# Spreading the norm and retention factors across partitions with split f32r matmuls, and staging the identity for it

A Trainium2 kernel in raw Bass, reviewed for correctness before it was run.

## The reference

~~~python
import math
import jax, jax.numpy as jnp
from jax import lax
import numpy as np
D_MODEL = 1024
BATCH = 1
SEQ = 512
DEPTH = 2
EPS = 1e-6
D_FF = 2816
RET_HEADS = 4
RET_DK = 128
RET_DV = 256
RET_QK = RET_HEADS * RET_DK
RET_V = RET_HEADS * RET_DV
RET_CHUNK = 128
ROPE_BASE = 10000.0
DIL_CONFIGS = ((128, 1), (512, 4), (2048, 16))
DIL_HEADS_PER_GROUP = 4
DIL_HEADS = DIL_HEADS_PER_GROUP * len(DIL_CONFIGS)
DIL_DH = 128
DIL_WIDTH = DIL_HEADS * DIL_DH
DIL_OUT = DIL_HEADS_PER_GROUP * DIL_DH
N_BUCKETS = 32
MAX_DISTANCE = 1024
NEG = -1e30
IN_SIZES = (RET_QK, RET_QK, RET_V, RET_V, DIL_WIDTH, DIL_WIDTH, DIL_WIDTH, D_MODEL, D_MODEL)
IN_WIDTH = sum(IN_SIZES)
IN_SPLITS = tuple(int(s) for s in np.cumsum(IN_SIZES)[:-1])
kernel_name = "hybrid_retention_dilated_macaron_encoder"
def rmsnorm(x, g):
    x32 = x.astype(jnp.float32)
    r = lax.rsqrt(jnp.mean(x32 * x32, axis=-1, keepdims=True) + EPS)
    return (x32 * r * g).astype(x.dtype)
def swiglu(h, w_gate, w_up, w_down):
    return (jax.nn.silu(h @ w_gate) * (h @ w_up)) @ w_down
def rope(t, pos):
    half = t.shape[-1] // 2
    inv = ROPE_BASE ** (-jnp.arange(half, dtype=jnp.float32) / half)
    ang = pos[:, None] * inv[None, :]
    cos, sin = jnp.cos(ang), jnp.sin(ang)
    t1, t2 = t[..., :half], t[..., half:]
    return jnp.concatenate([t1 * cos - t2 * sin, t1 * sin + t2 * cos], axis=-1)
def _retention_dir(q, k, v, log_gamma, strict):
    B, H, S, dk = q.shape
    dv = v.shape[-1]
    C = RET_CHUNK
    N = S // C
    qc = q.reshape(B, H, N, C, dk)
    kc = k.reshape(B, H, N, C, dk)
    vc = v.reshape(B, H, N, C, dv)
    idx = jnp.arange(C, dtype=jnp.float32)
    diff = idx[:, None] - idx[None, :]
    mask = (diff > 0) if strict else (diff >= 0)
    lg = log_gamma[:, None, None]
    dmat = jnp.where(mask[None], jnp.exp(lg * jnp.maximum(diff, 0.0)[None]), 0.0)
    scores = jnp.einsum('bhncd,bhnjd->bhncj', qc, kc) * dmat[None, :, None]
    o_inner = jnp.einsum('bhncj,bhnje->bhnce', scores, vc)
    q_decay = jnp.exp(log_gamma[:, None] * (idx + 1.0)[None])
    k_decay = jnp.exp(log_gamma[:, None] * (C - 1.0 - idx)[None])
    chunk_decay = jnp.exp(log_gamma * C)
    def step(state, xs):
        qn, kn, vn = xs
        cross = jnp.einsum('bhcd,bhde->bhce', qn * q_decay[None, :, :, None], state)
        state = state * chunk_decay[None, :, None, None] + jnp.einsum(
            'bhcd,bhce->bhde', kn * k_decay[None, :, :, None], vn)
        return state, cross
    xs = (jnp.moveaxis(qc, 2, 0), jnp.moveaxis(kc, 2, 0), jnp.moveaxis(vc, 2, 0))
    state0 = jnp.zeros((B, H, dk, dv), jnp.float32)
    _, cross = lax.scan(step, state0, xs)
    out = o_inner + jnp.moveaxis(cross, 0, 2)
    return out.reshape(B, H, S, dv)
def retention(q, k, v, g, decay_exp, norm_g):
    B, S, _ = q.shape
    dtype = q.dtype
    pos = jnp.arange(S, dtype=jnp.float32)
    heads = lambda t, d: t.astype(jnp.float32).reshape(B, S, RET_HEADS, d).transpose(0, 2, 1, 3)
    qh = rope(heads(q, RET_DK), pos)
    kh = rope(heads(k, RET_DK), pos) * (RET_DK ** -0.5)
    vh = heads(v, RET_DV)
    log_gamma = jnp.log1p(-jnp.exp2(-decay_exp.astype(jnp.float32)))
    fwd = _retention_dir(qh, kh, vh, log_gamma[0], strict=False)
    flip = lambda t: jnp.flip(t, axis=2)
    bwd = flip(_retention_dir(flip(qh), flip(kh), flip(vh), log_gamma[1], strict=True))
    o = fwd + bwd
    o = o * lax.rsqrt(jnp.mean(o * o, axis=-1, keepdims=True) + EPS)
    o = o.transpose(0, 2, 1, 3).reshape(B, S, RET_V) * norm_g
    return (jax.nn.silu(g.astype(jnp.float32)) * o).astype(dtype)
def t5_bucket(rel):
    nb = N_BUCKETS // 2
    max_exact = nb // 2
    ret = jnp.where(rel > 0, nb, 0)
    n = jnp.abs(rel)
    nf = jnp.maximum(n, 1).astype(jnp.float32)
    large = max_exact + (jnp.log(nf / max_exact) / math.log(MAX_DISTANCE / max_exact)
                         * (nb - max_exact)).astype(jnp.int32)
    large = jnp.minimum(large, nb - 1)
    return ret + jnp.where(n < max_exact, n, large)
def _dilated_group(q, k, v, bias, d, R):
    B, Hg, S, dh = q.shape
    L = S // d
    nb = -(-L // R)
    Lp = nb * R
    def by_residue(t):
        t = t.reshape(B, Hg, L, d, dh).transpose(0, 1, 3, 2, 4)
        return jnp.pad(t, ((0, 0), (0, 0), (0, 0), (0, Lp - L), (0, 0)))
    def windows(t):
        t = jnp.pad(by_residue(t), ((0, 0), (0, 0), (0, 0), (R, R), (0, 0)))
        t = t.reshape(B, Hg, d, nb + 2, R, dh)
        return jnp.concatenate([t[:, :, :, 0:nb], t[:, :, :, 1:nb + 1], t[:, :, :, 2:nb + 2]], axis=-2)
    qs = by_residue(q).reshape(B, Hg, d, nb, R, dh)
    kw = windows(k)
    vw = windows(v).astype(jnp.float32)
    n_i = jnp.arange(nb)[:, None, None]
    a_i = jnp.arange(R)[None, :, None]
    c_i = jnp.arange(3 * R)[None, None, :]
    j_abs = (n_i - 1) * R + c_i
    valid = (j_abs >= 0) & (j_abs < L) & (jnp.abs(c_i - R - a_i) <= R)
    s = jnp.einsum('bhrnid,bhrnjd->bhrnij', qs, kw).astype(jnp.float32) + bias[None, :, None, None]
    s = jnp.where(valid[None, None, None], s, NEG)
    m = jnp.max(s, axis=-1, keepdims=True)
    p = jnp.exp(s - m)
    den = jnp.sum(p, axis=-1)
    o = jnp.einsum('bhrnij,bhrnjd->bhrnid', p, vw) / den[..., None]
    lse = m[..., 0] + jnp.log(den)
    o = o.reshape(B, Hg, d, Lp, dh)[:, :, :, :L].transpose(0, 1, 3, 2, 4).reshape(B, Hg, S, dh)
    lse = lse.reshape(B, Hg, d, Lp)[..., :L].transpose(0, 1, 3, 2).reshape(B, Hg, S)
    return o, lse
def dilated_attention(q, k, v, q_norm, k_norm, rel_bias):
    B, S, _ = q.shape
    dtype = q.dtype
    heads = lambda t: t.reshape(B, S, DIL_HEADS, DIL_DH).transpose(0, 2, 1, 3)
    qh = rmsnorm(heads(q), q_norm) * (DIL_DH ** -0.5)
    kh = rmsnorm(heads(k), k_norm)
    vh = heads(v)
    outs, lses = [], []
    for gi, (window, d) in enumerate(DIL_CONFIGS):
        R = window // (2 * d)
        sl = slice(gi * DIL_HEADS_PER_GROUP, (gi + 1) * DIL_HEADS_PER_GROUP)
        a_i = jnp.arange(R)[:, None]
        c_i = jnp.arange(3 * R)[None, :]
        bucket = t5_bucket((c_i - R - a_i) * d)
        bias = rel_bias[bucket][..., sl].transpose(2, 0, 1).astype(jnp.float32)
        o, lse = _dilated_group(qh[:, sl], kh[:, sl], vh[:, sl], bias, d, R)
        outs.append(o)
        lses.append(lse)
    w = jax.nn.softmax(jnp.stack(lses, axis=0), axis=0)
    out = jnp.sum(w[..., None] * jnp.stack(outs, axis=0), axis=0)
    return out.transpose(0, 2, 1, 3).reshape(B, S, DIL_OUT).astype(dtype)
def setup_inputs(seed: int = 0) -> dict:
    key = jax.random.key(seed)
    ks = jax.random.split(key, 24)
    f32 = jnp.float32
    nrm = lambda k, shape, fan_in: jax.random.normal(k, shape, f32) * (fan_in ** -0.5)
    gain = lambda k, shape: 1.0 + 0.02 * jax.random.normal(k, shape, f32)
    decay_exp = (5.0 + jnp.arange(RET_HEADS, dtype=f32))[None, None, :] + \
        0.25 * jax.random.uniform(ks[9], (DEPTH, 2, RET_HEADS), f32)
    return {
        "x": jax.random.normal(ks[0], (BATCH, SEQ, D_MODEL), f32),
        "rel_bias": 0.2 * jax.random.normal(ks[1], (N_BUCKETS, DIL_HEADS), f32),
        "norm_ffn1": gain(ks[2], (DEPTH, D_MODEL)),
        "ffn1_gate": nrm(ks[3], (DEPTH, D_MODEL, D_FF), D_MODEL),
        "ffn1_up": nrm(ks[4], (DEPTH, D_MODEL, D_FF), D_MODEL),
        "ffn1_down": nrm(ks[5], (DEPTH, D_FF, D_MODEL), D_FF),
        "norm_mix": gain(ks[6], (DEPTH, D_MODEL)),
        "w_in": nrm(ks[7], (DEPTH, D_MODEL, IN_WIDTH), D_MODEL),
        "b_gate": 0.02 * jax.random.normal(ks[8], (DEPTH, 2 * D_MODEL), f32),
        "ret_decay_exp": decay_exp,
        "ret_norm": gain(ks[10], (DEPTH, RET_V)),
        "w_ret_o": nrm(ks[11], (DEPTH, RET_V, D_MODEL), RET_V),
        "dil_q_norm": gain(ks[12], (DEPTH, DIL_DH)),
        "dil_k_norm": gain(ks[13], (DEPTH, DIL_DH)),
        "w_dil_o": nrm(ks[14], (DEPTH, DIL_OUT, D_MODEL), DIL_OUT),
        "w_out": nrm(ks[15], (DEPTH, D_MODEL, D_MODEL), D_MODEL),
        "norm_ffn2": gain(ks[16], (DEPTH, D_MODEL)),
        "ffn2_gate": nrm(ks[17], (DEPTH, D_MODEL, D_FF), D_MODEL),
        "ffn2_up": nrm(ks[18], (DEPTH, D_MODEL, D_FF), D_MODEL),
        "ffn2_down": nrm(ks[19], (DEPTH, D_FF, D_MODEL), D_FF),
    }
def reference(x, rel_bias, norm_ffn1, ffn1_gate, ffn1_up, ffn1_down, norm_mix, w_in,
              b_gate, ret_decay_exp, ret_norm, w_ret_o, dil_q_norm, dil_k_norm, w_dil_o,
              w_out, norm_ffn2, ffn2_gate, ffn2_up, ffn2_down):
    for l in range(DEPTH):
        x = x + 0.5 * swiglu(rmsnorm(x, norm_ffn1[l]), ffn1_gate[l], ffn1_up[l], ffn1_down[l])
        h = rmsnorm(x, norm_mix[l])
        z = h @ w_in[l]
        rq, rk, rv, rg, dq, dk, dv, g_ret, g_dil = jnp.split(z, IN_SPLITS, axis=-1)
        y_ret = retention(rq, rk, rv, rg, ret_decay_exp[l], ret_norm[l]) @ w_ret_o[l]
        y_dil = dilated_attention(dq, dk, dv, dil_q_norm[l], dil_k_norm[l], rel_bias) @ w_dil_o[l]
        gates = jax.nn.sigmoid(jnp.concatenate([g_ret, g_dil], axis=-1) + b_gate[l])
        merged = gates[..., :D_MODEL] * y_ret + gates[..., D_MODEL:] * y_dil
        x = x + merged @ w_out[l]
        x = x + 0.5 * swiglu(rmsnorm(x, norm_ffn2[l]), ffn2_gate[l], ffn2_up[l], ffn2_down[l])
    return x
_drawn_inputs = setup_inputs
def setup_inputs(seed=0):
    import zlib
    import numpy as np
    out = dict(_drawn_inputs(seed))
    spreads = {}
    factors = {'rel_bias': 3.463,
     'norm_ffn1': 3.932,
     'norm_mix': 2.862,
     'b_gate': 8.0,
     'ret_norm': 6.281,
     'dil_q_norm': 8.0,
     'dil_k_norm': 8.0,
     'norm_ffn2': 5.128}
    for name, (base, spread) in spreads.items():
        noise = np.random.default_rng([zlib.crc32(name.encode()), seed]).standard_normal(out[name].shape)
        drawn = base * np.exp(spread * noise) if base else spread * noise
        out[name] = __import__('jax').numpy.asarray(drawn.astype(out[name].dtype))
    for name, factor in factors.items():
        out[name] = (out[name] * factor).astype(out[name].dtype)
    return out
~~~

## The kernel before

This version passed the check below.

Parts that the change does not touch are left out, as marked.

~~~python
import math
from typing import NamedTuple
import numpy as np
import concourse.bass as bass
from concourse import mybir
from contextlib import ExitStack
P = 128
SEQ, D_MODEL, DEPTH, D_FF = 512, 1024, 2, 2816
RET_HEADS, RET_DK, RET_DV = 4, 128, 256
DIL_GROUPS, DIL_HPG, DIL_DH = 3, 4, 128
N_BUCKETS, MAX_DISTANCE, EPS, NEG = 32, 1024, 1e-6, -1e30
KT = D_MODEL // P
NB = SEQ // P
C_RQ, C_RK, C_RV, C_RG = 0, 512, 1024, 2048
C_DQ, C_DK, C_DV, C_GR, C_GD = 3072, 4608, 6144, 7680, 8704
GRP = 256
GROUPS = D_FF // GRP
PLAIN = 3
FAST = GROUPS - PLAIN
PAIRS = FAST // 2
DOWNS = 2 + PAIRS
PIECE, RING, PROD = 1024, 6, 7
ITEMS_PAIR, TILES_PAIR = 2 * PROD + 2, 2 * PROD + 8
PAIR_ITEM, PAIR_TILE = 3 * PLAIN, 4 * PLAIN + 16
FFN_ITEMS, FFN_TILES = PAIR_ITEM + PAIRS * ITEMS_PAIR, PAIR_TILE + PAIRS * TILES_PAIR
TOK = SEQ // 2
S1, S3, N2, S4, A11, A12, A22 = range(7)
PRODUCTS = ((0, A11), (1, S1), (3, S3), (2, N2), (0, A12), (3, A22), (1, S4))
NC, NT, WD = 2 * NB - 1, 2 * NB + 1, 2 * P
NG, GT = 8, SEQ // 8
BIASES, DECAYS = 4 * P, NC * P
PERM = 2 * P + 2 * NB
BIASED = (0, 4, 7, 10, 13)
R_N = (0, 8, 16)
R_BG, R_RN, R_QN, R_KN, ROWS = 24, 40, 48, 49, 50
# ... lines 36 to 41 left out
HEAD_TILES = [2, 4, 4, 2, 4, 4, 4, 4]
MERGE_TILES = [2, 1, 1, 1, 1, 2] + [2, 8, 2, 2, 2] * (KT // 2 - 1) + [8]
MERGE_UNITS = len(MERGE_TILES)
MIX_TILES = HEAD_TILES * RET_HEADS + MERGE_TILES
MIX_UNITS = len(MIX_TILES)
HEAD_BASE, MERGE_BASE = 0, len(HEAD_TILES) * RET_HEADS
QKV_UNITS = [8 * n + i for n in range(RET_HEADS) for i in (1, 2, 4, 5, 6, 7)]
ITEMS_LAYER, TILES_LAYER = 2 * FFN_ITEMS + MIX_UNITS, 2 * FFN_TILES + sum(MIX_TILES)
FIRST_CREDIT = 9
FREE = 1
LO_CREDIT = 2
TOKEN_COLS = (((C_RV, 2, RET_DV), (C_DQ, 1, P)),
              ((C_DK, 1, P), (C_DQ + 4 * P, 1, P), (C_DK + 4 * P, 1, P), (C_DV, 1, P)),
              ((C_DQ + 8 * P, 1, P), (C_DK + 8 * P, 1, P), (C_DV + 4 * P, 1, P), (C_DV + 8 * P, 1, P)))
WIDTHS = (3 * P, 4 * P, 4 * P)
QKV_PARTS = ((0, 0, 5), (0, 5, 8), (1, 0, 4), (1, 4, 8), (2, 0, 4), (2, 4, 8))
QKV_WORDS = [(k1 - k0) * WIDTHS[t] for t, k0, k1 in QKV_PARTS]
QKV_DONE = (6, 16, 24)
QKV_CREDIT = 4
TURNS = ((2, 1), (0, 0), (1, 1), (3, 2), (4, 1), (5, 0))
def unit(layer, fixed, loop=0, loop_units=0, loop_tiles=0):
    def turns(first, last):
        return sum(1 for i in range(first, last) if i % 2 == fixed % 2 and i not in QKV_UNITS)
    return Unit(layer * ITEMS_LAYER + FFN_ITEMS + loop * loop_units + fixed, fixed % 2,
# ... lines 66 to 71 left out
def build(nc, x, rel_bias, rows_t, ffn1_gate, ffn1_up, ffn1_down, w_in,
# ... lines 73 to 75 left out
    ALU, ACT, AX = mybir.AluOpType, mybir.ActivationFunctionType, mybir.AxisListType
    ds = bass.ds
    x_spill = nc.dram_tensor("x_spill", [P, KT, SEQ], fp32, kind="Internal").ap()
    bias_diag = nc.dram_tensor("bias_diag", [DIL_GROUPS * DIL_HPG, NT * WD], fp32, kind="Internal")
    bias_full = nc.dram_tensor("bias_full", [P, DIL_HPG, BIASES], fp32, kind="Internal").ap()
    v_rows = nc.dram_tensor("v_rows", [P, NB, P], fp32, kind="Internal").ap()
    decay_diag = nc.dram_tensor("decay_diag", [DEPTH * RET_HEADS * NC, WD], fp32, kind="Internal")
    decay_full = nc.dram_tensor("decay_full", [P, DEPTH * RET_HEADS, NC, P], fp32, kind="Internal").ap()
# ... lines 84 to 89 left out
    with ctx:
        def sb(name, shape, dt=fp32):
            return ctx.enter_context(nc.sbuf_tensor(name, shape, dt))
        def sem(name):
            return ctx.enter_context(nc.semaphore(name))
# ... lines 95 to 114 left out
        order = lambda t: t.rearrange("p (d k) -> p d k", d=2)
        st = small(0, 16).rearrange("p (d s k) -> p d s k", d=2, s=2)
        st_flat = small(0, 16).rearrange("p (d n) -> p d n", d=2)
        neg_max = order(small(16, 8))
        sp_x = small(24, 64)
        other = small(88, 16).rearrange("p (d k s) -> p d k s", d=2, s=2)
        e_x = small(104, 16).rearrange("p (s d k) -> p s d k", s=2, d=2)
        w_x = small(120, 16).rearrange("p (s d k) -> p s d k", s=2, d=2)
        top, den, rden, coef = (order(small(136 + 8 * k, 8)) for k in range(4))
        ident = sb("ident", [P, P])
        ones = sb("ones", [P, 2])
        eps_c = sb("eps_c", [P, 1])
        params = sb("params", [P, DEPTH * ROWS])
        pars = [params[:, ROWS * l:ROWS * (l + 1)] for l in range(DEPTH)]
        gqs = sb("gqs", [P, DEPTH])
        work = sb("work", [P, 16, SEQ])
        flat = work[:, :, :].rearrange("p t n -> p (t n)")
        def tiny(name, n=NB):
            return sb(name, [P, n])
        n_var, n_seed, n_a, n_b, r_col = (tiny(f"n_{k}") for k in ("var", "seed", "a", "b", "r"))
        t_var, t_seed, t_a, t_b, t_r = (tiny(f"t_{k}") for k in ("var", "seed", "a", "b", "r"))
        NQ = 2 * DIL_GROUPS * NB
        qk_ss, rqk = tiny("q_ss", NQ), tiny("q_rqk", NQ)
        q_raw, q_var, q_seed, q_a, q_b, q_y, r6, rr6 = (work[:, 15, NQ * k:NQ * (k + 1)] for k in range(8))
        relb = sb("relb", [N_BUCKETS + 1, 12])
        d_e, d_y, d_w, d_ln, d_d, d_s, d_s2, d_p, d_lg, d_m = (
            qk_ss[0:56, 2 * k:2 * k + 2] for k in range(10))
        PB = [ctx.enter_context(nc.psum_tensor(f"proj{i}", [P, SEQ], fp32)) for i in range(4)]
        AB = [ctx.enter_context(nc.psum_tensor(f"acc{i}", [P, SEQ], fp32)) for i in range(4)]
        LAST_BANKS = AB + PB[2:4] + AB[2:4]
# ... lines 145 to 168 left out
        PLAIN_BANKS, PAIR_BANKS = AB + PB[0:2] + AB[0:2], AB + PB[2:4] + AB[0:2]
# ... lines 170 to 183 left out
        sq_out = work[:, 12:14, :]
        ret_og = [work[:, 10, :], work[:, 11, :]]
        ret_sq = [work[:, 9, :], work[:, 14, :]]
        mg_gate, mg_sigm = [work[:, 0:2, :], work[:, 10:12, :]], [work[:, 2:4, :], work[:, 12:14, :]]
        merged_t = work[:, 14, :], work[:, 15, :]
        onehot = [work[0:N_BUCKETS + 1, t, :] for t in (8, 9, 10, 11, 13)]
        bdiag = [raw[0:12, 2, 0:512], raw[0:12, 2, 512:1024], work[0:12, 14, :], work[0:12, 15, :], raw[0:12, 2, 1024:1280]]
        bias_banks = (PB[2], PB[3], AB[1], AB[2], AB[3])
        dist, dneg, dpos = cos_r[0:56, 0:WD], cos_r[0:56, WD:2 * WD], sin_r[0:56, 0:WD]
        ident_in, x_in, ones_set = sem("ident_in"), [sem(f"x_in{i}") for i in range(4)], sem("ones_set")
        bias_in, decay_in, dist_in, params_in, rope_in = (
            sem(k) for k in ("bias_in", "decay_in", "dist_in", "params_in", "rope_in"))
        relb_one = sem("relb_one")
        first_hi = sem("first_hi")
        bias_mm, bias_evicted = sem("bias_mm"), sem("bias_evicted")
        bias_first = sem("bias_first")
        dstep, d_exp, d_log, decay_done = sem("dstep"), sem("d_exp"), sem("d_log"), sem("decay_done")
        bias_out, decay_out, bias_exp, decay_exp = (sem(k) for k in ("bias_out", "decay_out", "bias_exp", "decay_exp"))
        raw_landed = [sem("raw_landed0"), sem("raw_landed1")]
# ... lines 203 to 242 left out
        def _(sp):
# ... lines 244 to 247 left out
            def slot(u, n=2048):
                return raw[:, u.slot:u.slot + 1, 0:n]
            def cols256(u, w, layer, col):
                v = slot(u).rearrange("p o (k c) -> p o k c", c=2 * P)
                load(u, [(v[:, :, k:k + 4, :], w[:, ds(layer, 1), k:k + 4, ds(col, 2 * P)]) for k in (0, 4)])
            def two_cols128(u, w, layer, col0, col1):
                v = slot(u).rearrange("p o (k c) -> p o k c", c=2 * P)
                load(u, [(v[:, :, :, 0:P], w[:, ds(layer, 1), :, ds(col0, P)]),
                         (v[:, :, :, P:2 * P], w[:, ds(layer, 1), :, ds(col1, P)])])
            def cols128(u, w, layer, col, kt):
                v = slot(u, kt * P).rearrange("p o (k c) -> p o k c", c=P)
                load(u, [(v[:, :, k:k + kt // 2, :], w[:, ds(layer, 1), k:k + kt // 2, ds(col, P)]) for k in (0, kt // 2)])
            def qkv_cols(u, layer, n, i):
# ... lines 261 to 264 left out
                for col, blocks, step in TOKEN_COLS[t]:
                    sp.dma_start(v[:, :, :, at:at + blocks * P],
                                 win_v[:, ds(layer, 1), k0:k1, ds(col + n * step, blocks * P)]).then_inc(qkv_landed[i], 16)
                    at += blocks * P
            def gate_up(l, f, which, half, q):
# ... lines 270 to 358 left out
            for c in range(4):
                sp.dma_start(xs[:, 2 * c:2 * c + 2, :], x.rearrange("(k p) n -> p k n", p=P)[:, 2 * c:2 * c + 2, :]).then_inc(x_in[c], 16)
            gate_up(0, 0, 1, 0, 0)
            gate_up(0, 0, 1, 1, 0)
# ... lines 363 to 395 left out
        def _(pool):
# ... lines 397 to 423 left out
            def weight_edges(l, f):
                F4, I0 = 2 * l + f, ffn_item(l, f) + LO_CREDIT + PAIR_ITEM
                def edges(n, item):
# ... lines 427 to 429 left out
                    if n:
                        pool.wait_ge(weights_lo, item + 2)
                        pool.wait_ge(t_ready, 2 * (FAST * F4 + n - 1) + 1)
                    pool.tensor_tensor(t1_sum, b12, b11, ALU.subtract).then_inc(edge_ready, 1)
                    pool.wait_ge(edge_ready, 2 * (FAST * F4 + n) + 1)
                    pool.wait_ge(ffn_landed[1][1], 16 * (q + 1))
                    pool.tensor_tensor(b12, b22, b12, ALU.subtract).then_inc(edge_ready, 1)
                if F4 == 0:
                    pool.wait_ge(decay_out, 16)
# ... lines 439 to 451 left out
        def _(pe):
# ... lines 453 to 458 left out
            def tile_cols(u, bank, t, fresh=None, width=2 * P, between={}):
                tile_of(w_hi[u.slot], w_lo[u.slot], bank, t, fresh, width, between)
            def tile_of(hi, lo, bank, t, fresh=None, width=2 * P, between={}):
                for k in range(KT):
                    for step in between.get(k, ()):
# ... lines 464 to 467 left out
                    last = three(bank[:, :], hi[:, c:c + P], lo[:, c:c + P], h_hi[:, k, :], h_lo[:, k, :], k == 0, k == KT - 1)
                last.then_inc(tiles_done, 1)
            def tile_tokens(u, bank, b, i):
                t, k0, k1 = QKV_PARTS[i]
                w, rows = WIDTHS[t], slice(b * P, (b + 1) * P)
                for k in range(k0, k1):
                    c = (k - k0) * w
                    last = three(bank[:, 0:w], h_hi[:, k, rows], h_lo[:, k, rows],
                                 w_hi[u.slot][:, c:c + w], w_lo[u.slot][:, c:c + w], k == 0, k == KT - 1)
                last.then_inc(tiles_done, 1)
            def norm_sums(N):
                pe.wait_ge(ssq_added, 3 * (N + 1))
                if N == 0:
                    pe.wait_ge(ones_set, 1)
                for b in range(NB):
                    last = pe.matmul(AB[0][:, b:b + 1], ssq[:, b * P:(b + 1) * P], ones[:, 0:1], start=True, stop=True)
                last.then_inc(norm_sum, 1)
            def spread(bank, col):
                for b in range(NB):
                    last = pe.matmul(bank[:, b * P:(b + 1) * P], col(b).to_broadcast([P, P]), ident[:, :],
                                     start=True, stop=True)
                return last
            def norm_spread(N):
                pe.wait_ge(norm_newton, 8 * N + 8)
                if N == 0:
                    pe.wait_ge(ident_in, 16)
                spread(AB[1], lambda b: r_col[:, b:b + 1]).then_inc(norm_bcast, 1)
            def ffn(l, f):
                F4, N, I0 = 2 * l + f, 3 * l + 2 * f, ffn_item(l, f)
                c0, g0 = PLAIN * F4, GROUPS * F4
                def split_done(item):
                    pe.wait_ge(weights_lo, I0 + item + 1 + LO_CREDIT)
                def two_pieces(slot):
                    return ring_hi[:, slot * PIECE:(slot + 2) * PIECE], ring_lo[:, slot * PIECE:(slot + 2) * PIECE]
                def gate(item, slot, q, first=False):
                    split_done(item)
                    for t in (0, 1):
# ... lines 505 to 518 left out
                def down_two(item, e, q, slot):
# ... lines 520 to 530 left out
                    for m in range(KT):
                        if m >= 6:
                            pe.wait_ge(ffn_x, 8 * (DOWNS * F4 + e) + m + 3)
                            first(m)
                        down_part(slot + 2, 1, m, PLAIN_BANKS[m], False, True).then_inc(tiles_done, 1)
                def down_pair(item, i, slot):
                    e, q, F = 2 + i, PLAIN + 2 * i, FAST * F4 + 2 * i + 1
                    first = lambda m: down_part(slot, 0, m, PAIR_BANKS[m], True, False)
                    second = lambda m: down_part(slot + 2, 1, m, PAIR_BANKS[m], False, True).then_inc(tiles_done, 1)
                    split_done(item)
                    pe.wait_ge(hid_lo, 2 * (g0 + q) + 2)
# ... lines 542 to 556 left out
                def product(item, slot, bank, op):
                    split_done(item)
                    for t in (0, 1):
                        for k in range(4):
                            c = slot * PIECE + k * GRP + t * P
                            last = three(bank[:, t * TOK:(t + 1) * TOK], ring_hi[:, c:c + P], ring_lo[:, c:c + P],
                                         op_hi[op][:, k, :], op_lo[op][:, k, :], k == 0, k == 3)
                    last.then_inc(tiles_done, 1)
                def pair(i):
                    I = PAIR_ITEM + ITEMS_PAIR * i
                    for g in (0, 1):
                        F = FAST * F4 + 2 * i + g
# ... lines 569 to 591 left out
                for m in range(KT):
                    bank_free(0, m)
                    down_part(2, 1, m, AB[m % 4], True, True).then_inc(tiles_done, 1)
                gate(5, 4, 2)
                split_done(6)
# ... lines 597 to 603 left out
            def dil_scores(H, i):
# ... lines 605 to 615 left out
                pe.matmul(bank[:, 2 * P:3 * P], xs[:, 2, t], xs[:, 3, t], start=True, stop=True)
                pe.matmul(bank[:, 3 * P:4 * P], xs[:, 4, t], xs[:, 5, t], start=True, stop=True).then_inc(dil_s, 1)
            def dil_move(H, l):
                pe.wait_ge(perm_in, 16 * (l + 1))
                pe.wait_ge(st_spread, H + 1)
                pe.wait_ge(ret_o_read, 4 * H + 4)
                pe.matmul(AB[2][:, 32:64], to_block, sp_x[:, 0:32], start=True, stop=True)
                pe.matmul(AB[2][:, 0:32], to_tile, sp_x[:, 32:64], start=True, stop=True).then_inc(st_moved, 1)
            def dil_turn(H, i):
                pe.wait_ge(dil_p, 8 * H + 2 * i + 2)
# ... lines 626 to 638 left out
            def dil_near(H):
# ... lines 640 to 643 left out
                for i in range(1, NB):
                    for c in (0, 1):
                        last = pe.matmul(o[:, 2 * i - 1:2 * i + 1], dil_v[:, 0, i - 1 + c, :], s_t[i][:, c * P:(c + 1) * P],
                                         start=False, stop=i == NB - 1 and c == 1)
                last.then_inc(dil_pv, 1)
            def ret_scores(H, n, a):
                if a == 0:
# ... lines 651 to 654 left out
                t = slice(a * P, (a + 1) * P)
                three(AB[0][:, :], k_hi[:, t], k_lo[:, t], q_split(y_hi_flat, n), q_split(y_lo_flat, n), True, True).then_inc(ret_s, 1)
            def ret_values(H, n, a):
                if a == 0:
# ... lines 659 to 661 left out
                for e in (0, 1):
                    c = (a % 2) * RET_DV + e * P
                    last = three(AB[2 + e][:, :], ret_v_hi[:, a, e * P:(e + 1) * P], v_lo[a // 2][:, c:c + P],
                                 pt_split(y_hi_flat, n, a), pt_split(y_lo_flat, n, a), a == 0, a == NB - 1)
                last.then_inc(ret_pv, 1)
            def qk_turn(H, i):
                x, bank = TURNS[i]
# ... lines 669 to 680 left out
                for b in range(NB):
                    last = pe.transpose(AB[bank][:, b * P:(b + 1) * P], xs[:, x, b * P:(b + 1) * P], ident[:, :])
                last.then_inc(qk_turned, 1)
            def bank_read(H, g, b):
                pe.wait_ge(qkv_read, 8 * H + 4 * (g - 1) + b + 1 + QKV_CREDIT)
            def heads(l, n, prev, first=None):
                H = 4 * l + n
# ... lines 688 to 757 left out
                for b in range(NB):
                    bank_read(H, 1, b)
                    tile_tokens(u, PB[b], b, 4)
                    if b == 1:
                        pe.wait_ge(ret_sq_added, H + 1)
                        pe.wait_ge(ret_p, 4 * H + 4 + FREE)
                        for c in range(NB):
                            last = pe.matmul(AB[0][:, c:c + 1], ret_sq[0][:, c * P:(c + 1) * P], ones[:, 0:1],
                                             start=True, stop=True)
                        last.then_inc(ret_sum, 1)
                u = at(7)
                begin(u)
                tile_tokens(u, PB[0], 0, 5)
                pe.wait_ge(ret_newton, 8 * H + 8)
                pe.wait_ge(ret_o_read, 4 * H + 4)
                spread(AB[3], lambda b: t_r[:, b:b + 1]).then_inc(ret_bcast, 1)
                qk_turn(H, 0)
                tile_tokens(u, PB[1], 1, 5)
                tile_tokens(u, PB[2], 2, 5)
                qk_turn(H, 1)
                qk_turn(H, 2)
                qk_turn(H, 3)
                tile_tokens(u, PB[3], 3, 5)
            def merge(l):
                def gate(u, M, t, at=None, width=2 * P, between={}):
                    pe.wait_ge(mg_scaled, 2 * M + t + 1)
                    tile_cols(u, PB[t], t if at is None else at, width=width, between=between)
                def branch(u, M, t, k0, k1, col, between={}):
                    pe.wait_ge(mg_y, 2 * M + 2)
                    product(u, PB[2 + t], k0, k1, col, between)
                def product(u, bank, k0, k1, col, between={}):
                    for k in range(k0, k1):
                        for step in between.get(k, ()):
                            step()
                        c = (k - col) * P
                        last = three(bank[:, :], w_hi[u.slot][:, c:c + P], w_lo[u.slot][:, c:c + P],
                                     y_hi[:, k, :], y_lo[:, k, :], k == k0, k == k1 - 1)
                    last.then_inc(tiles_done, 1)
                def gates(u, M):
                    begin(u)
# ... lines 798 to 872 left out
            for c, bank in enumerate(bias_banks):
                w = min(512, NT * WD - 512 * c)
                pe.matmul(bank[0:12, 0:w], relb[:, :], onehot[c][:, 0:w], start=True, stop=True).then_inc(bias_mm, 1)
            for l in range(DEPTH):
                ffn(l, 0)
# ... lines 878 to 883 left out
        def _(act):
# ... lines 885 to 1106 left out
            def heads(l, n, prev, first=None):
                H = 4 * l + n
                at = lambda k: unit(l, HEAD_BASE + k, n, 8, 28)
                T = at(0).tile
# ... lines 1111 to 1143 left out
                for e in (0, 1):
                    act.wait_ge(rope_step, 6 * H + 6)
                    act.wait_ge(rg_scaled, 2 * H + e + 1)
                    act.activation(work[:, 10 + e, :], silu[:, e, :], ACT.Sigmoid).then_inc(rg_sig, 1)
                if prev:
                    dil_out(H - 1, n - 1)
# ... lines 1150 to 1227 left out
                    split(at(5))
                    gate(M0 + 2 * p + 1, 2 * p + 1, 1, 1)
                    if p < KT // 2 - 1:
                        split(at(6))
                    merged_hi(M0 + 2 * p + 1, 1)
                first_split(l, 1)
            act.sem_inc(qkv_read, QKV_CREDIT)
            act.dma_start(d_e[:, :], decay_rows).then_inc(decay_in, 16)
            act.dma_start(params[:, :], rows_t).then_inc(params_in, 16)
            act.dma_start(ident[:, :], c_ident).then_inc(ident_in, 16)
            act.wait_ge(decay_in, 16)
            act.activation(d_y[:, :], d_e[:, :], ACT.Exp, scale=-math.log(2.0)).then_inc(d_exp, 1)
            act.wait_ge(d_exp, 1)
            act.activation(d_w[:, :], d_y[:, :], ACT.Copy, scale=-1.0, bias=1.0).then_inc(d_exp, 1)
            act.wait_ge(d_exp, 2)
            act.activation(d_ln[:, :], d_w[:, :], ACT.Ln).then_inc(d_log, 1)
            act.wait_ge(ffn_landed[0][0], 16)
            act.activation(ring_hi[:, 0:PIECE], raw[:, 0, 0:PIECE], ACT.Copy).then_inc(first_hi, 1)
            act.wait_ge(ffn_landed[0][1], 16)
            act.activation(ring_hi[:, PIECE:2048], raw[:, 0, PIECE:2048], ACT.Copy).then_inc(weights_hi, 1)
            act.wait_ge(params_in, 16)
            for m in range(KT):
                act.wait_ge(x_in[m // 2], 16)
                gained_hi(0, m)
            act.wait_ge(ffn_landed[1][0], 16)
            act.wait_ge(ffn_landed[1][1], 16)
            act.activation(ring_hi[:, 2 * PIECE:4 * PIECE], raw[:, 1, :], ACT.Copy).then_inc(weights_hi, 1)
            for m in range(KT):
                square(m)
            for c in range(1, 5):
                w = min(512, NT * WD - 512 * c)
                act.wait_ge(bias_mm, c + 1)
                act.activation(bdiag[c][:, 0:w], bias_banks[c][0:12, 0:w], ACT.Copy).then_inc(bias_evicted, 1)
            for l in range(DEPTH):
                par, gq = pars[l], gqs[:, l:l + 1]
                ffn(l, 0)
                act.activation(gq, par[:, R_QN:R_QN + 1], ACT.Copy, scale=DIL_DH ** -0.5).then_inc(gq_ready, 1)
# ... lines 1265 to 1276 left out
        def _(dve):
            def split(u, n=2048):
                dve.wait_ge(weights_hi, u.index + 1)
                dve.tensor_tensor(w_lo[u.slot][:, 0:n], raw[:, u.slot, 0:n], w_hi[u.slot][:, 0:n].bitcast(fp32),
                                  ALU.subtract).then_inc(weights_lo, 1)
            def done(tile):
                dve.wait_ge(tiles_done, tile + 1 + FIRST_CREDIT)
            def gained_lo(N, m):
                dve.wait_ge(h_hi_ready, 8 * N + m + 1)
                dve.scalar_tensor_tensor(h_lo[:, m, :], xs[:, m, :], pars[N // 3][:, R_N[N % 3] + m:R_N[N % 3] + m + 1],
                                         h_hi[:, m, :].bitcast(fp32), ALU.mult, ALU.subtract).then_inc(h_lo_ready, 1)
            def rsqrt(y, y0, a, b, var, counter, at):
                def step(i, ins):
                    ins.then_inc(counter, 1)
                    if i < 7:
                        dve.wait_ge(counter, at + i + 1)
                step(0, dve.tensor_scalar(y0.bitcast(mybir.dt.int32), var.bitcast(mybir.dt.int32), -0.5, float(0x5F3759DF), ALU.mult, ALU.add))
                step(1, dve.tensor_tensor(a, y0, y0, ALU.mult))
                step(2, dve.tensor_tensor(b, a, var, ALU.mult))
                step(3, dve.scalar_tensor_tensor(a, b, -10.0 / 3, b, ALU.add, ALU.mult))
                step(4, dve.scalar_tensor_tensor(b, a, 5.0, y0, ALU.add, ALU.mult))
                step(5, dve.scalar_tensor_tensor(a, b, -0.5 * 27 / 512, b, ALU.mult, ALU.mult))
                step(6, dve.tensor_tensor(y0, a, var, ALU.mult))
                step(7, dve.scalar_tensor_tensor(y, y0, 9.0 / 16, b, ALU.add, ALU.mult))
            def add_squares(N):
                dve.wait_ge(x_squared, KT * (N + 1))
                for i, n in enumerate((4, 2)):
                    dve.tensor_tensor(n_sq[:, 0:n, :], n_sq[:, 0:n, :], n_sq[:, n:2 * n, :], ALU.add).then_inc(ssq_added, 1)
                    dve.wait_ge(ssq_added, 3 * N + i + 1)
                dve.tensor_tensor(ssq, n_sq[:, 0, :], n_sq[:, 1, :], ALU.add).then_inc(ssq_added, 1)
            def norm_factor(N):
                dve.wait_ge(norm_sum, N + 1)
                dve.tensor_scalar(n_var[:, :], AB[0][:, 0:NB], 1.0 / D_MODEL, EPS, ALU.mult, ALU.add).then_inc(norm_var, 1)
                dve.wait_ge(norm_var, N + 1)
                rsqrt(*(k[:, :] for k in (r_col, n_seed, n_a, n_b, n_var)), norm_newton, 8 * N)
            def first_split(l, f):
                dve.wait_ge(weights_hi, ffn_item(l, f) + 1)
                dve.tensor_tensor(ring_lo[:, 0:2048], raw[:, 0, :], ring_hi[:, 0:2048].bitcast(fp32), ALU.subtract).then_inc(weights_lo, 1)
            def ffn(l, f, norm_after):
                F4, N, I0, T0 = 2 * l + f, 3 * l + 2 * f, ffn_item(l, f), ffn_tile(l, f)
                c0, g0 = PLAIN * F4, GROUPS * F4
                def lo(item, slot, words, source):
                    dve.wait_ge(weights_hi, I0 + item + 1)
                    c = slice(slot * PIECE, slot * PIECE + words)
                    dve.tensor_tensor(ring_lo[:, c], source, ring_hi[:, c].bitcast(fp32), ALU.subtract).then_inc(weights_lo, 1)
                def gates(q, tile):
                    for t in (0, 1):
# ... lines 1324 to 1328 left out
                def ups(q, tile):
# ... lines 1330 to 1336 left out
                    for t in (0, 1):
                        dve.wait_ge(hid_hi, 2 * (g0 + q) + t + 1)
                        dve.tensor_tensor(y_lo[:, 2 * half + t, :], hidden[:, t, :], y_hi[:, 2 * half + t, :].bitcast(fp32),
                                          ALU.subtract).then_inc(hid_lo, 1)
                def add_down(e, tile, m, banks=AB * 2):
                    done(T0 + tile + m)
                    dve.wait_ge(ffn_x, 8 * (DOWNS * F4 + e) + m + 1)
                    dve.scalar_tensor_tensor(xs[:, m, :], banks[m][:, :], 0.5, xs[:, m, :], ALU.mult, ALU.add).then_inc(ffn_x, 1)
                def operand_lo(n, op):
                    dve.wait_ge(op_hi_ready, 7 * F4 + n + 1)
                    dve.tensor_tensor(op_lo[op], op_src[op], op_hi[op].bitcast(fp32), ALU.subtract).then_inc(op_lo_ready, 1)
                def t2(i, g):
                    dve.wait_ge(edge_ready, 2 * (FAST * F4 + 2 * i + g) + 2)
                    dve.tensor_tensor(t2_sum, t1_sum, b22, ALU.subtract).then_inc(t_ready, 1)
                def t4(i, g):
                    dve.wait_ge(ffn_landed[0][1], 16 * (g0 + PLAIN + 2 * i + g + 1))
# ... lines 1353 to 1356 left out
                def pair(i, last):
                    B, I = PAIR_TILE + TILES_PAIR * i, PAIR_ITEM + ITEMS_PAIR * i
                    G = g0 + PLAIN + 2 * i
                    def sums(g):
                        F = FAST * F4 + 2 * i + g
# ... lines 1362 to 1382 left out
                    def hidden_hi(g):
                        F = FAST * F4 + 2 * i + g
# ... lines 1385 to 1392 left out
                    def hidden_lo(g):
                        F = FAST * F4 + 2 * i + g
# ... lines 1395 to 1397 left out
                    def y_low(g, n):
                        dve.wait_ge(hid_hi, 2 * (G + g) + n + 1)
                        dve.tensor_tensor(y_half(y_lo, g, 1 - n), hidden_half[1 - n], y_half(y_hi, g, 1 - n).bitcast(fp32),
                                          ALU.subtract).then_inc(hid_lo, 1)
                    piece_lo(i, 0, 2)
                    piece_lo(i, 0, 3)
# ... lines 1404 to 1539 left out
            def dil_spread(H, l):
                dve.wait_ge(perm_in, 16 * (l + 1))
                dve.wait_ge(dil_exp, 8 * H + 8)
                dve.tensor_tensor(sp_x.rearrange("p (d k n) -> p d k n", d=2, k=NB),
                                  st_flat.unsqueeze(2).to_broadcast([P, 2, NB, 8]),
                                  row_of.unsqueeze(3).to_broadcast([P, 2, NB, 8]), ALU.mult).then_inc(st_spread, 1)
            def dil_step(H, i, ins):
                ins.then_inc(st_step, 1)
                dve.wait_ge(st_step, 10 * H + i)
            def dil_gather(H):
# ... lines 1550 to 1556 left out
                step(3, dve.tensor_tensor(top, st[:, :, 0, :], other[:, :, :, 0], ALU.max))
                dve.tensor_tensor(e_x[:, 0], st[:, :, 0, :], top, ALU.subtract).then_inc(st_step, 1)
                dve.tensor_tensor(e_x[:, 1], other[:, :, :, 0], top, ALU.subtract).then_inc(st_step, 1)
            def dil_combine(H):
                step = lambda i, ins: dil_step(H, i, ins)
# ... lines 1562 to 1570 left out
            def dil_out(H, j):
                dve.wait_ge(dil_hi, H + 1)
                dve.tensor_tensor(y_lo[:, ds(8 + j, 1), :], AB[3][:, :].unsqueeze(1),
                                  y_hi[:, ds(8 + j, 1), :].bitcast(fp32), ALU.subtract).then_inc(dil_lo, 1)
            def rope(H, i, between=()):
                dve.wait_ge(swapped, 4 * H + 2 * i + 2)
# ... lines 1577 to 1582 left out
            def rope_lo(H, n, i):
                hi, lo = (k_hi, k_lo) if i else (q_split(y_hi_flat, n), q_split(y_lo_flat, n))
                dve.wait_ge(ret_qk_hi, 2 * H + i + 1)
                dve.tensor_tensor(lo, xs[:, 6 + i, :], hi.bitcast(fp32), ALU.subtract).then_inc(ret_qk_lo, 1)
            def ret_decay(H, a):
                dve.wait_ge(ret_s, 4 * H + a + 1)
# ... lines 1589 to 1621 left out
            def scores_lo(H, n, a):
                dve.wait_ge(ret_pt_hi, 4 * H + a + 1)
                dve.tensor_tensor(pt_split(y_lo_flat, n, a), ret_pt[a % 2], pt_split(y_hi_flat, n, a).bitcast(fp32),
                                  ALU.subtract).then_inc(ret_pt_lo, 1)
            def heads(l, n, prev, first=None):
                H = 4 * l + n
                at = lambda k: unit(l, HEAD_BASE + k, n, 8, 28)
                T = at(0).tile
                if first is not None:
                    add_squares(first)
                split(at(1), QKV_WORDS[0])
                if first is not None:
                    norm_factor(first)
                    dve.wait_ge(norm_newton, 8 * first + 8)
                    dve.tensor_copy(r6[:, :].rearrange("p (t b) -> p t b", b=NB),
                                    r_col[:, :].unsqueeze(1).to_broadcast([P, 6, NB])).then_inc(r6_ready, 1)
                    dve.wait_ge(r6_ready, 2 * l + 1)
                    dve.tensor_tensor(rr6[:, :], r6[:, :], r6[:, :], ALU.mult).then_inc(r6_ready, 1)
                    dve.wait_ge(r_ready, first + 1)
                    dve.wait_ge(rope_in, 32 * (l + 1))
                    dve.tensor_tensor(cos_r[:, :], cos_r[:, :], r_b[:, :], ALU.mult).then_inc(rope_tables, 1)
                    dve.tensor_tensor(sin_r[:, :], sin_r[:, :], r_b[:, :], ALU.mult).then_inc(rope_tables, 1)
                    dve.wait_ge(rope_tables, 2 * l + 2)
# ... lines 1645 to 1669 left out
                for a in (0, 2):
                    dve.tensor_tensor(v_lo[a // 2], work[:, a // 2, :],
                                      ret_v_hi[:, a:a + 2, :].rearrange("p b n -> p (b n)").bitcast(fp32),
                                      ALU.subtract).then_inc(ret_v_lo_ready, 1)
                done(T + 11)
                dve.tensor_tensor(silu[:, 1, :], PB[3][:, :], r_b[:, :], ALU.mult).then_inc(rg_scaled, 1)
# ... lines 1676 to 1678 left out
                for e in (0, 1):
                    dve.wait_ge(rg_sig, 2 * H + e + 1)
                    dve.tensor_tensor(silu[:, e, :], silu[:, e, :], work[:, 10 + e, :], ALU.mult).then_inc(silu_ready, 1)
                ret_decay(H, 0)
                scores_lo(H, n, 0)
# ... lines 1684 to 1687 left out
                ret_decay(H, 2)
                scores_lo(H, n, 2)
                ret_decay(H, 3)
                scores_lo(H, n, 3)
                qk_reduce(H, 0)
                split(at(7), QKV_WORDS[5])
                dve.wait_ge(ret_sum, H + 1)
                dve.tensor_scalar(t_var[:, :], AB[0][:, 0:NB], 1.0 / RET_DV, EPS, ALU.mult, ALU.add).then_inc(ret_var, 1)
                dve.wait_ge(ret_var, H + 1)
                rsqrt(*(k[:, :] for k in (t_r, t_seed, t_a, t_b, t_var)), ret_newton, 8 * H)
                qk_reduce(H, 1)
                qk_vars(H, 0, l)
                qk_factors(H, 0)
                split(at(8))
                dve.wait_ge(ret_bcast, H + 1)
                for e in (0, 1):
                    dve.tensor_tensor(ret_og[e], ret_og[e], AB[3][:, :], ALU.mult).then_inc(ret_y, 1)
                for e in (0, 1):
                    dve.wait_ge(ret_y, 4 * H + 1 + e)
                    dve.tensor_tensor(ret_og[e], ret_og[e], silu[:, e, :], ALU.mult).then_inc(ret_y, 1)
                for e in (0, 1):
                    dve.wait_ge(ret_hi, 2 * H + e + 1)
                    dve.tensor_tensor(y_lo[:, ds(2 * n + e, 1), :], ret_og[e].unsqueeze(1),
                                      y_hi[:, ds(2 * n + e, 1), :].bitcast(fp32), ALU.subtract).then_inc(ret_lo, 1)
                qk_vars(H, 1, l)
                qk_factors(H, 1)
            def merge(l):
# ... lines 1715 to 1725 left out
                def merged_lo(M, half):
                    dve.wait_ge(mg_hi_ready, M + 1)
                    dve.tensor_tensor(mg_lo[:, half, :], merged_t[half], mg_hi[:, half, :].bitcast(fp32), ALU.subtract).then_inc(mg_lo_ready, 1)
                def add_out(u, q, m, banks=AB * 2):
                    done(u.tile + m)
# ... lines 1731 to 1733 left out
                T = unit(l, MERGE_BASE).tile
# ... lines 1735 to 1800 left out
            dve.sem_inc(ffn_x, 8)
            dve.memset(ones[:, :], 1.0).then_inc(ones_set, 1)
            dve.memset(relb[N_BUCKETS:N_BUCKETS + 1, :], 1.0).then_inc(relb_one, 1)
            def decay_logs():
# ... lines 1805 to 1870 left out
def token_distances():
    w = np.arange(WD)[None, :] - (P - 1)
    d = (4 * w + (np.arange(NC)[:, None] - 3)).astype(np.float32)
    return np.tile(d, (DEPTH * RET_HEADS, 1))
# ... lines 1875 to 1884 left out
_INS = ["rel_bias", "ffn1_gate", "ffn1_up", "ffn1_down", "w_in", "w_ret_o", "w_dil_o", "w_out",
        "ffn2_gate", "ffn2_up", "ffn2_down"]
_ROWS = ["norm_ffn1", "norm_mix", "norm_ffn2", "b_gate", "ret_norm", "dil_q_norm", "dil_k_norm"]
# ... lines 1888 to 1891 left out
def kernel(**inputs):
# ... lines 1893 to 1902 left out
    args = {k.removeprefix("in_"): nc.dram_tensor(k, a.shape, mybir.dt.from_np(a.dtype), kind="ExternalInput").ap()
            for k, a in arrays.items()}
    out = nc.dram_tensor("out", (D_MODEL, SEQ), mybir.dt.float32, kind="ExternalOutput").ap()
# ... lines 1906 to 1909 left out
~~~

## The change

The per-token reciprocal square roots `r_col` and `t_r` are spread along the free dimension by matmuls against the identity, which used to run in fp32. The change splits each factor into an f32r high half and an f32r remainder on the Vector engine. It then accumulates two f32r matmuls per 128-column block, keeping nearly fp32 accuracy with cheaper passes. The identity becomes an f32r tensor, rounded by the Scalar engine from a staging area in `work`, with an fp32 view kept for the transposes. The Newton counters grow from eight to ten increments per use.

~~~diff
--- before.py
+++ after.py
@@ -120,19 +120,20 @@
         other = small(88, 16).rearrange("p (d k s) -> p d k s", d=2, s=2)
         e_x = small(104, 16).rearrange("p (s d k) -> p s d k", s=2, d=2)
         w_x = small(120, 16).rearrange("p (s d k) -> p s d k", s=2, d=2)
         top, den, rden, coef = (order(small(136 + 8 * k, 8)) for k in range(4))
-        ident = sb("ident", [P, P])
+        ident_r = sb("ident", [P, P], f32r)
+        ident = ident_r[:, :].bitcast(fp32)
         ones = sb("ones", [P, 2])
-        eps_c = sb("eps_c", [P, 1])
         params = sb("params", [P, DEPTH * ROWS])
         pars = [params[:, ROWS * l:ROWS * (l + 1)] for l in range(DEPTH)]
         gqs = sb("gqs", [P, DEPTH])
         work = sb("work", [P, 16, SEQ])
         flat = work[:, :, :].rearrange("p t n -> p (t n)")
         def tiny(name, n=NB):
             return sb(name, [P, n])
         n_var, n_seed, n_a, n_b, r_col = (tiny(f"n_{k}") for k in ("var", "seed", "a", "b", "r"))
+        n_hi, n_lo, t_hi, t_lo = (sb(k, [P, NB], f32r) for k in ("n_hi", "n_lo", "t_hi", "t_lo"))
         t_var, t_seed, t_a, t_b, t_r = (tiny(f"t_{k}") for k in ("var", "seed", "a", "b", "r"))
         NQ = 2 * DIL_GROUPS * NB
         qk_ss, rqk = tiny("q_ss", NQ), tiny("q_rqk", NQ)
         q_raw, q_var, q_seed, q_a, q_b, q_y, r6, rr6 = (work[:, 15, NQ * k:NQ * (k + 1)] for k in range(8))
@@ -189,9 +190,10 @@
         onehot = [work[0:N_BUCKETS + 1, t, :] for t in (8, 9, 10, 11, 13)]
         bdiag = [raw[0:12, 2, 0:512], raw[0:12, 2, 512:1024], work[0:12, 14, :], work[0:12, 15, :], raw[0:12, 2, 1024:1280]]
         bias_banks = (PB[2], PB[3], AB[1], AB[2], AB[3])
         dist, dneg, dpos = cos_r[0:56, 0:WD], cos_r[0:56, WD:2 * WD], sin_r[0:56, 0:WD]
-        ident_in, x_in, ones_set = sem("ident_in"), [sem(f"x_in{i}") for i in range(4)], sem("ones_set")
+        ident_in, ident_set = sem("ident_in"), sem("ident_set")
+        x_in, ones_set = [sem(f"x_in{i}") for i in range(4)], sem("ones_set")
         bias_in, decay_in, dist_in, params_in, rope_in = (
             sem(k) for k in ("bias_in", "decay_in", "dist_in", "params_in", "rope_in"))
         relb_one = sem("relb_one")
         first_hi = sem("first_hi")
@@ -481,18 +483,19 @@
                     pe.wait_ge(ones_set, 1)
                 for b in range(NB):
                     last = pe.matmul(AB[0][:, b:b + 1], ssq[:, b * P:(b + 1) * P], ones[:, 0:1], start=True, stop=True)
                 last.then_inc(norm_sum, 1)
-            def spread(bank, col):
+            def spread(bank, hi, lo):
                 for b in range(NB):
-                    last = pe.matmul(bank[:, b * P:(b + 1) * P], col(b).to_broadcast([P, P]), ident[:, :],
-                                     start=True, stop=True)
+                    o = bank[:, b * P:(b + 1) * P]
+                    pe.matmul(o, hi[:, b:b + 1].to_broadcast([P, P]), ident_r[:, :], start=True, stop=False)
+                    last = pe.matmul(o, lo[:, b:b + 1].to_broadcast([P, P]), ident_r[:, :], start=False, stop=True)
                 return last
             def norm_spread(N):
-                pe.wait_ge(norm_newton, 8 * N + 8)
+                pe.wait_ge(norm_newton, 10 * N + 10)
                 if N == 0:
-                    pe.wait_ge(ident_in, 16)
-                spread(AB[1], lambda b: r_col[:, b:b + 1]).then_inc(norm_bcast, 1)
+                    pe.wait_ge(ident_set, 1)
+                spread(AB[1], n_hi, n_lo).then_inc(norm_bcast, 1)
             def ffn(l, f):
                 F4, N, I0 = 2 * l + f, 3 * l + 2 * f, ffn_item(l, f)
                 c0, g0 = PLAIN * F4, GROUPS * F4
                 def split_done(item):
@@ -767,11 +770,11 @@
                         last.then_inc(ret_sum, 1)
                 u = at(7)
                 begin(u)
                 tile_tokens(u, PB[0], 0, 5)
-                pe.wait_ge(ret_newton, 8 * H + 8)
+                pe.wait_ge(ret_newton, 10 * H + 10)
                 pe.wait_ge(ret_o_read, 4 * H + 4)
-                spread(AB[3], lambda b: t_r[:, b:b + 1]).then_inc(ret_bcast, 1)
+                spread(AB[3], t_hi, t_lo).then_inc(ret_bcast, 1)
                 qk_turn(H, 0)
                 tile_tokens(u, PB[1], 1, 5)
                 tile_tokens(u, PB[2], 2, 5)
                 qk_turn(H, 1)
@@ -1233,15 +1236,17 @@
                 first_split(l, 1)
             act.sem_inc(qkv_read, QKV_CREDIT)
             act.dma_start(d_e[:, :], decay_rows).then_inc(decay_in, 16)
             act.dma_start(params[:, :], rows_t).then_inc(params_in, 16)
-            act.dma_start(ident[:, :], c_ident).then_inc(ident_in, 16)
+            act.dma_start(work[:, 7, 0:P], c_ident).then_inc(ident_in, 16)
             act.wait_ge(decay_in, 16)
             act.activation(d_y[:, :], d_e[:, :], ACT.Exp, scale=-math.log(2.0)).then_inc(d_exp, 1)
             act.wait_ge(d_exp, 1)
             act.activation(d_w[:, :], d_y[:, :], ACT.Copy, scale=-1.0, bias=1.0).then_inc(d_exp, 1)
             act.wait_ge(d_exp, 2)
             act.activation(d_ln[:, :], d_w[:, :], ACT.Ln).then_inc(d_log, 1)
+            act.wait_ge(ident_in, 16)
+            act.activation(ident_r[:, :], work[:, 7, 0:P], ACT.Copy).then_inc(ident_set, 1)
             act.wait_ge(ffn_landed[0][0], 16)
             act.activation(ring_hi[:, 0:PIECE], raw[:, 0, 0:PIECE], ACT.Copy).then_inc(first_hi, 1)
             act.wait_ge(ffn_landed[0][1], 16)
             act.activation(ring_hi[:, PIECE:2048], raw[:, 0, PIECE:2048], ACT.Copy).then_inc(weights_hi, 1)
@@ -1251,8 +1256,9 @@
                 gained_hi(0, m)
             act.wait_ge(ffn_landed[1][0], 16)
             act.wait_ge(ffn_landed[1][1], 16)
             act.activation(ring_hi[:, 2 * PIECE:4 * PIECE], raw[:, 1, :], ACT.Copy).then_inc(weights_hi, 1)
+            act.wait_ge(ident_set, 1)
             for m in range(KT):
                 square(m)
             for c in range(1, 5):
                 w = min(512, NT * WD - 512 * c)
@@ -1297,8 +1303,13 @@
                 step(4, dve.scalar_tensor_tensor(b, a, 5.0, y0, ALU.add, ALU.mult))
                 step(5, dve.scalar_tensor_tensor(a, b, -0.5 * 27 / 512, b, ALU.mult, ALU.mult))
                 step(6, dve.tensor_tensor(y0, a, var, ALU.mult))
                 step(7, dve.scalar_tensor_tensor(y, y0, 9.0 / 16, b, ALU.add, ALU.mult))
+            def halves_of(y, hi, lo, counter, at):
+                dve.wait_ge(counter, at)
+                dve.tensor_copy(hi[:, :], y[:, :]).then_inc(counter, 1)
+                dve.wait_ge(counter, at + 1)
+                dve.tensor_tensor(lo[:, :], y[:, :], hi[:, :].bitcast(fp32), ALU.subtract).then_inc(counter, 1)
             def add_squares(N):
                 dve.wait_ge(x_squared, KT * (N + 1))
                 for i, n in enumerate((4, 2)):
                     dve.tensor_tensor(n_sq[:, 0:n, :], n_sq[:, 0:n, :], n_sq[:, n:2 * n, :], ALU.add).then_inc(ssq_added, 1)
@@ -1307,9 +1318,10 @@
             def norm_factor(N):
                 dve.wait_ge(norm_sum, N + 1)
                 dve.tensor_scalar(n_var[:, :], AB[0][:, 0:NB], 1.0 / D_MODEL, EPS, ALU.mult, ALU.add).then_inc(norm_var, 1)
                 dve.wait_ge(norm_var, N + 1)
-                rsqrt(*(k[:, :] for k in (r_col, n_seed, n_a, n_b, n_var)), norm_newton, 8 * N)
+                rsqrt(*(k[:, :] for k in (r_col, n_seed, n_a, n_b, n_var)), norm_newton, 10 * N)
+                halves_of(r_col, n_hi, n_lo, norm_newton, 10 * N + 8)
             def first_split(l, f):
                 dve.wait_ge(weights_hi, ffn_item(l, f) + 1)
                 dve.tensor_tensor(ring_lo[:, 0:2048], raw[:, 0, :], ring_hi[:, 0:2048].bitcast(fp32), ALU.subtract).then_inc(weights_lo, 1)
             def ffn(l, f, norm_after):
@@ -1631,9 +1643,9 @@
                     add_squares(first)
                 split(at(1), QKV_WORDS[0])
                 if first is not None:
                     norm_factor(first)
-                    dve.wait_ge(norm_newton, 8 * first + 8)
+                    dve.wait_ge(norm_newton, 10 * first + 8)
                     dve.tensor_copy(r6[:, :].rearrange("p (t b) -> p t b", b=NB),
                                     r_col[:, :].unsqueeze(1).to_broadcast([P, 6, NB])).then_inc(r6_ready, 1)
                     dve.wait_ge(r6_ready, 2 * l + 1)
                     dve.tensor_tensor(rr6[:, :], r6[:, :], r6[:, :], ALU.mult).then_inc(r6_ready, 1)
@@ -1693,9 +1705,10 @@
                 split(at(7), QKV_WORDS[5])
                 dve.wait_ge(ret_sum, H + 1)
                 dve.tensor_scalar(t_var[:, :], AB[0][:, 0:NB], 1.0 / RET_DV, EPS, ALU.mult, ALU.add).then_inc(ret_var, 1)
                 dve.wait_ge(ret_var, H + 1)
-                rsqrt(*(k[:, :] for k in (t_r, t_seed, t_a, t_b, t_var)), ret_newton, 8 * H)
+                rsqrt(*(k[:, :] for k in (t_r, t_seed, t_a, t_b, t_var)), ret_newton, 10 * H)
+                halves_of(t_r, t_hi, t_lo, ret_newton, 10 * H + 8)
                 qk_reduce(H, 1)
                 qk_vars(H, 0, l)
                 qk_factors(H, 0)
                 split(at(8))
~~~

## The check

The check is the build for the chip, then a run in the instruction-level simulator with its race detector on. The run must end, and the outputs must be finite and agree with the reference within bounds. The ways it can end:

A. it passes
B. a data race: two accesses to the same memory (SBUF, PSUM or DRAM) that nothing orders, a PSUM bank conflict among them
C. a semaphore race: a wait that different increments can meet, or an increment or clear that is not ordered with a wait and can change what the wait sees
D. deadlock or hang: instructions wait on each other for ever, whether the build finds the cycle, the simulator stops, or the run times out
E. NaN or inf turns up in an output or on the way
F. wrong values: finite, but they differ from the reference by more than the check allows
G. a read of memory that was never written or still holds another tile's data, or an access out of bounds
H. the build refuses the kernel: no space, an operand or instruction that the hardware rules do not allow, or a check of the builder such as low-precision accumulation
I. the chip stops the program with an error

## The review, before the run

**Counter arithmetic.** `rsqrt` still makes 8 increments, now from base `10 * N` or `10 * H`. `halves_of` waits for base+8, copies (base+9), waits for base+9, then subtracts (base+10).
- For N=0 the PE waits for 10. For N=1 the base is 10, the first internal wait is 11 and the PE waits for 20.
- For `ret_newton` the last head, H=7, runs from 70 to 80.
- The `r6` copy waits for `10 * first + 8`, the point where `r_col` is complete.
- All increments on each counter come from DVE in order, so no other increment can satisfy a wait.
- A leftover `8 * N` wait in an omitted region would release early. All visible waits on these two counters were rescaled.

**Reuse of `n_hi`/`n_lo` and `t_hi`/`t_lo`.** The next write follows `dve.wait_ge(norm_sum, N + 1)` or `dve.wait_ge(ret_sum, H + 1)`. Those increments come from matmuls later in PE order than the previous `spread`. Matmuls complete in program order, so the old reads are done. This is the ordering `r_col` and `t_r` already relied on.

**Read after write inside the split.** The copy waits for the last Newton step. The subtract waits for the copy before reading `hi`. The PE waits for the subtract. Safe.

**PSUM.** Each block issues `start=True, stop=False` and then `start=False, stop=True` on the same 128 columns, before the next block starts.
- The next start clears the bank's written-bits but not its data (the Trainium skill, "PSUM — Partial Sum Buffer"). The earlier block has already received both addends, so nothing is lost.
- The returned `last` is the final low matmul, so `norm_bcast` and `ret_bcast` cover all eight.
- The bank guards are unchanged, including `pe.wait_ge(ret_o_read, 4 * H + 4)` for `AB[3]`.

**Identity staging.** The DMA writes `work[:, 7, 0:P]`. ACT waits for `ident_in` at 16 and copies into `ident_r`, incrementing `ident_set`.
- PE waits for `ident_set` in `norm_spread(0)`. The visible transposes come later in PE order, so they are covered too.
- Tile 7 is very likely `n_sq[:, 7]`: eight squares are folded as 4+4, and the one-hot tiles avoid 0 to 7. The added `act.wait_ge(ident_set, 1)` before `square(m)` orders the staging read before that overwrite.
- The visible startup scratch uses tiles 8–11 and 13–15, `raw`, `cos_r`, `sin_r` and `qk_ss`, so nothing shown uses tile 7 earlier.

**Deadlock.** ACT's new waits depend only on a DMA and a copy that it issued earlier. `halves_of` waits only on DVE's own increments. No cycle is added.

**Shapes and dtypes.**
- `hi[:, b:b+1].to_broadcast([P, P])` as stationary gives out[m,n] = hi[n] against the identity, as before.
- Both operands are f32r, and each is written through an f32r output, including the identity.
- `ident` is now an access pattern, and the transposes' `ident[:, :]` still slices it as fp32.
- A zero-step f32r stationary operand is new among the visible lines. The fp32 form was accepted.

**Numerics.** 0 and 1 are exact in f32r. Provided the f32r write rounds, `lo` holds the rounding residue of `hi`, so hi+lo keeps almost the whole fp32 mantissa. The existing three-product matmuls rest on the same split. `r_col` itself remains fp32 for `r6`.

**Least trusted place.** Build-time acceptance deserves the least trust. Four 16-byte tensors per partition and one semaphore are added, while only `eps_c` is removed. SBUF looks crowded, with scratch aliased into `qk_ss` and `work`. No use of `eps_c` is visible, but a leftover one would stop the build. The zero-step f32r operand also belongs here. No shown line demonstrates a violation.

Chances: A 0.79, B 0.05, C 0.01, D 0.01, E 0.01, F 0.03, G 0.01, H 0.08, I 0.01.

Forecast: A.

## The result

The version passed the check. It also gave the right result on a Trainium2 chip.

## An earlier try

An earlier version of this change failed with a data race:

~~~text
RaceCondition: Single-core race (core 0)
WRITE(work) without proper synchronization with prior op READ(work) which is Activation instruction #7, but this WRITE is only synchronized with Activation instructions through #5.
Prior Instruction I-10157 : ACT Activation wait:S[ident_in]>=16 out=[dt.float32r@ident_set:[[128, 128], [1, 128]]] in=[dt.float32@work_set+3584:[[8192, 128], [1, 128]], 0, 1, 0] func=ActivationFunctionType.Copy  update:S[ident_set]++1
Current Instruction I-10189 : ACT Activation out=[dt.float32@work_set+3584:[[8192, 128], [1, 512]]] in=[dt.float32@xs_set+3584:[[4096, 128], [1, 512]], 0, 1, 0] func=ActivationFunctionType.Square  update:S[x_squared]++1
~~~

From that version to this one:

~~~diff
--- before.py
+++ after.py
@@ -1251,18 +1251,19 @@
             act.wait_ge(ffn_landed[0][1], 16)
             act.activation(ring_hi[:, PIECE:2048], raw[:, 0, PIECE:2048], ACT.Copy).then_inc(weights_hi, 1)
             act.wait_ge(params_in, 16)
             for m in range(KT):
                 act.wait_ge(x_in[m // 2], 16)
                 gained_hi(0, m)
             act.wait_ge(ffn_landed[1][0], 16)
             act.wait_ge(ffn_landed[1][1], 16)
             act.activation(ring_hi[:, 2 * PIECE:4 * PIECE], raw[:, 1, :], ACT.Copy).then_inc(weights_hi, 1)
+            act.wait_ge(ident_set, 1)
             for m in range(KT):
                 square(m)
             for c in range(1, 5):
                 w = min(512, NT * WD - 512 * c)
                 act.wait_ge(bias_mm, c + 1)
                 act.activation(bdiag[c][:, 0:w], bias_banks[c][0:12, 0:w], ACT.Copy).then_inc(bias_evicted, 1)
             for l in range(DEPTH):
                 par, gq = pars[l], gqs[:, l:l + 1]
                 ffn(l, 0)
~~~

## Why

**The reused staging tile.** The identity lands in `work[:, 7, 0:P]`, and ACT copies it into `ident_r`. The earlier race report places the squares there too: the `Square` writes at `work_set+3584`, and 3584 / 512 = 7, so `square(7)` overwrites the staging area. Both instructions are on ACT, yet the report counts the read as unordered with the write.

The ACT waits between them did not help. Those on `ffn_landed`, `params_in` and `x_in` count landed DMAs and say nothing about an earlier ACT instruction having completed. `act.wait_ge(ident_set, 1)` before the squares waits for the completion increment of the copy itself. The diff between the two versions is that one line, and the race is gone, so the runs decide this point.

**Identity handed to the PE.** The DMA now fills only the staging area. `act.wait_ge(ident_in, 16)` orders it before the copy, and `pe.wait_ge(ident_set, 1)` orders the copy before the first spread. The old wait on `ident_in` would say only that the staging area had landed, not that ACT had written `ident_r`. In this version the chain from ACT's own wait on `ident_set` through the squares, `ssq_added`, `norm_sum` and `norm_newton` appears to order the copy before that spread as well, so the PE's wait states the dependence directly (not run).

**Counters.** `rsqrt` gives 8 increments and `halves_of` gives 2, so the bases and PE waits move to multiples of ten, and the internal waits count from the new bases. With N = 0 the PE waits for 10, and with N = 1 for 20. The factor `r_col` is complete at base + 8, which is what `dve.wait_ge(norm_newton, 10 * first + 8)` asks for.

A leftover `8 * N + 8` in `norm_spread` would not stall; it would let the PE go early. At N = 0 it would be 8 where 10 is needed. At N = 4 it would be 40 where 50 is needed, and 40 is already reached at the end of N = 3 (not run). The `r6` copy is less exposed, because `halves_of`, called just before it on the same engine, already waits for `10 * N + 8`.

**Inside the split.** `dve.wait_ge(counter, at)` holds the copy until the last Newton step. `dve.wait_ge(counter, at + 1)` holds the subtraction until `hi` is written. Both are same-engine dependences, which need their own waits here.

**Two matmuls per block.** The high part has `start=True, stop=False` and the low part directly follows with `start=False, stop=True`. By the Trainium skill, "PSUM — Partial Sum Buffer", a starting matmul clears the written-bits of the whole bank but not the data. Each block has both addends before the next block starts.

Issuing all four high parts first would break this. The fourth start would clear the bits of blocks 0 to 2, and their low parts would replace the sums instead of adding to them (not run).

**Reuse of the halves.** `n_hi` and `n_lo` are rewritten only after `dve.wait_ge(norm_sum, N + 1)`, and the `t_` pair only after `dve.wait_ge(ret_sum, H + 1)`. Those increments come from PE matmuls later than the previous spread, and matmuls complete in program order. The printed lines do not show every call site, but the race detector accepted the order.

**Numerics and build.** `lo` is the residue of `hi`, and the identity holds only 0 and 1. The pass shows that the accuracy suffices and that the build accepts the zero-step f32r operand, the added tensors and the removal of `eps_c`.

**Not settled.** No run shows how much accuracy the low part contributes, or whether the identity had to be staged rather than loaded directly. Nothing shown gives the speed gained.

## On a chip

The version also gave the right result on a Trainium2 chip, so f32r rounding and the paired accumulation held there for the run made. Whether the earlier version's unordered write would have done harm on a chip is open, because only a race report is shown for it.

## The review in hindsight

The forecast of A was right. The step that decided it was the staging paragraph. It suspected that tile 7 is `n_sq[:, 7]`, and found that "The added `act.wait_ge(ident_set, 1)` before `square(m)` orders the staging read before that overwrite". The earlier race report names exactly this pair of accesses, at `work_set+3584`.

The counter arithmetic and the start/stop order were worked out with numbers or rules, and both held.

There is one real flaw of emphasis. The review put the least trust in build-time acceptance. The staging tile was the place where one missing line had failed, and the review did not say why ACT must wait for its own earlier instruction. The diff hinted at it: a wait by ACT on a semaphore that ACT alone increments points to an order needed between ACT's own instructions.

## What to carry to other kernels

When a load is moved into borrowed scratch, find the next writer of that scratch and the wait that covers the last read. For two compute instructions on ACT, or two on the Vector engine, being on the same engine does not count as order for the race detector, and a wait on a DMA semaphore does not cover the engine's own earlier reads unless that DMA itself waited for them.
When a helper gains increments, recompute every base, internal wait and consumer wait on its counter, since an old multiple can already be met by the previous trip.
When one PSUM matmul becomes an accumulating pair, finish each pair before the next start in the same bank.
